# A change to a kernel

A Trainium2 kernel in Tile. Each change is traced through the code before it is run; then its result is given, and at the end why.

## The inputs

From the reference program:

~~~python
D_MODEL = 2048
BATCH = 1
SEQ = 256
DEPTH = 1
GRID_W = 64
CTX_LEN = 256
EPS = 1e-6
M_HEADS = 8
M_HEAD_DIM = 128
M_WIDTH = M_HEADS * M_HEAD_DIM
M_CHUNK = 128
CONV_K = 5
F_BIAS_LO = 3.0
F_BIAS_HI = 6.0
A_HEADS = 8
A_HALF_DIM = 64
A_V_DIM = 2 * A_HALF_DIM
A_WIDTH = A_HEADS * A_V_DIM
Q_BLOCK = 128
ROPE_BASE = 10000.0
P_HEADS = 8
N_KEYS = 128
N_EXPERTS = N_KEYS * N_KEYS
P_KEY_DIM = 256
P_TOPK = 16
TOKEN_BLOCK = 128
IN_SIZES = (M_WIDTH, M_WIDTH, M_WIDTH, M_WIDTH, 4 * M_HEADS, A_WIDTH, A_WIDTH, A_WIDTH, D_MODEL, D_MODEL)
P_IN = sum(IN_SIZES)
GATE_OFFSET = 4 * M_WIDTH
kernel_name = 'hybrid_mlstm_diffattn_peer_dit_layer'
_drawn_inputs = setup_inputs
def setup_inputs(seed: int = 0) -> dict:
    key = jax.random.key(seed)
    ks = jax.random.split(key, 24)
    f32 = jnp.float32
    D = D_MODEL
    def nrm(k, shape, scale):
        return jax.random.normal(k, shape, f32) * scale
    f_bias = np.zeros((P_IN,), np.float32)
    f_lin = np.linspace(F_BIAS_LO, F_BIAS_HI, M_HEADS, dtype=np.float32)
    f_bias[GATE_OFFSET + M_HEADS:GATE_OFFSET + 2 * M_HEADS] = f_lin
    f_bias[GATE_OFFSET + 3 * M_HEADS:GATE_OFFSET + 4 * M_HEADS] = f_lin
    return {
        'x': nrm(ks[0], (BATCH, SEQ, D), 1.0),
        'c': nrm(ks[1], (BATCH, D), 1.0),
        'ctx': nrm(ks[2], (BATCH, CTX_LEN, D), 1.0),
        'c_ctx': nrm(ks[3], (D,), 1.0),
        'w_mod': nrm(ks[4], (DEPTH, D, 6 * D), 0.5 * D ** -0.5),
        'b_mod': nrm(ks[5], (DEPTH, 6 * D), 0.02),
        'norm1_w': 1.0 + nrm(ks[6], (DEPTH, D), 0.02),
        'w_in': nrm(ks[7], (DEPTH, D, P_IN), D ** -0.5),
        'b_in': nrm(ks[8], (DEPTH, P_IN), 0.02) + jnp.asarray(f_bias),
        'conv_w': nrm(ks[9], (DEPTH, CONV_K, 2 * M_WIDTH), CONV_K ** -0.5),
        'conv_b': nrm(ks[10], (DEPTH, 2 * M_WIDTH), 0.02),
        'm_norm_w': 1.0 + nrm(ks[11], (DEPTH, M_HEADS, M_HEAD_DIM), 0.02),
        'lambdas': nrm(ks[12], (DEPTH, 4, A_HALF_DIM), 0.1),
        'a_norm_w': 1.0 + nrm(ks[13], (DEPTH, A_V_DIM), 0.02),
        'w_pa': nrm(ks[14], (DEPTH, M_WIDTH, D), M_WIDTH ** -0.5),
        'w_pb': nrm(ks[15], (DEPTH, A_WIDTH, D), A_WIDTH ** -0.5),
        'w_out': nrm(ks[16], (DEPTH, D, D), D ** -0.5),
        'norm2_w': 1.0 + nrm(ks[17], (DEPTH, D), 0.02),
        'w_pq': nrm(ks[18], (DEPTH, D, P_HEADS * P_KEY_DIM), D ** -0.5),
        'sub_keys': nrm(ks[19], (DEPTH, P_HEADS, 2, N_KEYS, P_KEY_DIM // 2), (P_KEY_DIM // 2) ** -0.5),
        'expert_u': nrm(ks[20], (DEPTH, N_EXPERTS, D), D ** -0.5),
        'expert_v': nrm(ks[21], (DEPTH, N_EXPERTS, D), (P_HEADS * P_TOPK) ** -0.5),
        'final_norm_w': 1.0 + nrm(ks[22], (D,), 0.02),
    }
def setup_inputs(seed=0):
    import zlib
    import numpy as np
    out = dict(_drawn_inputs(seed))
    spreads = {}
    factors = {'b_mod': 3.341,
     'norm1_w': 8.0,
     'conv_b': 30.315,
     'm_norm_w': 8.0,
     'lambdas': 7.283,
     'a_norm_w': 8.0,
     'norm2_w': 8.0,
     'w_pq': 3.797,
     'sub_keys': 3.756,
     'expert_u': 4.238,
     'expert_v': 3.782,
     'final_norm_w': 7.997}
    for name, (base, spread) in spreads.items():
        noise = np.random.default_rng([zlib.crc32(name.encode()), seed]).standard_normal(out[name].shape)
        drawn = base * np.exp(spread * noise) if base else spread * noise
        out[name] = jnp.asarray(drawn.astype(out[name].dtype))
    for name, factor in factors.items():
        out[name] = (out[name] * factor).astype(out[name].dtype)
    return out
~~~

## The kernel

This version passes the check below. Parts that the changes do not touch are left out, as marked.

~~~python
import math
from contextlib import ExitStack
import numpy as np
import concourse.bass as bass
import concourse.tile as tile
from concourse import mybir
import concourse._compat as _compat
def _quiet(msg, *args, **kwargs):
    pass
_compat.warn_once_per_call_stack = _quiet
_compat.log.warn_once_per_call_stack = _quiet
F32 = mybir.dt.float32
# ... lines 13 to 15 left out
U32 = mybir.dt.uint32
AF = mybir.ActivationFunctionType
OP = mybir.AluOpType
AX = mybir.AxisListType
PSUM = bass.MemoryType.PSUM
DRAM = bass.MemoryType.DRAM
P = 128
D = 2048
T = 256
KT = D // P
HEADS = 8
EPS = 1e-6
LAM_INIT = 0.8 - 0.6 * math.exp(-0.3 * 0)
M_SCALE = 128 ** -0.5
A_SCALE = 64 ** -0.5
NEG = -3.4028235e38
OFF = {"qm": 0, "km": 1024, "vm": 2048, "zm": 3072, "gm": 4096, "qa": 4128, "ka": 5152,
       "va": 6176, "ga": 7200, "gb": 9248}
COLS = {"qm": 1024, "km": 1024, "vm": 1024, "zm": 1024, "qa": 1024, "ka": 1024, "va": 1024,
# ... lines 35 to 40 stand in the diff
N_BLOCKS = sum(CAPS)
NOWHERE = N_BLOCKS * P
N_EXPERTS = P * P
LIST_ORDER = [(0, 0), (0, 1)] + [b for i in range(31) for b in ((0, i + 2), (1, i), (2, i))] + [
    (0, 33), (1, 31), (0, 34), (2, 31), (1, 32), (2, 32)]
def build(tc, a, dump=None):
    nc = tc.nc
    mm = nc.tensor.matmul
    dump = dump or {}
    def show(name, t, *i):
        if name in dump:
            nc.sync.dma_start(dump[name][i] if i else dump[name], t)
    cst = tc.alloc_tile_pool(name="cst", bufs=1)
    dr = tc.alloc_tile_pool(name="dr", bufs=1, space=DRAM)
    def col(shape, name, src=None, dt=F32):
        t = cst.tile(shape, dt, name=name)
        if src is not None:
            nc.gpsimd.dma_start(t, src)
        return t
    def load(src, pool, bufs, queue=nc.sync):
        r = pool.tile([P, 1024], F32, name="raw", tag="raw", bufs=bufs)
        queue.dma_start(r, src)
        return r
    rings = []
    def stage(src, ring=None):
        if ring is None:
            ring = rings.pop(0)
            rings.append(ring)
        pool, bufs = ring
        r = load(src, pool, bufs[0])
        h = pool.tile([P, 1024], F32R, name="hi", tag="hi", bufs=bufs[1])
        nc.scalar.copy(h, r)
        l = pool.tile([P, 1024], F32R, name="lo", tag="lo", bufs=bufs[2])
# ... lines 74 to 81 stand in the diff
                yield a["w_pb" if kp < 4 else "w_pa"][blk, kp % 4]
        for n in ("w_out", "w_pq"):
            for i in range(32):
                yield a[n][i // 8, i % 8]
        for i in range(2 * P):
            yield a["expert_u"][i // 2, i % 2]
        for i in range(N_LIST, P):
            for hf_ in range(2):
                yield a["expert_v"][i * P:(i + 1) * P, hf_ * 1024:(hf_ + 1) * 1024]
    ahead = []
    todo = pieces()
    look = [1]
    def take():
        while len(ahead) < look[0]:
            src = next(todo, None)
            ahead.append(None if src is None else stage(src))
        return ahead.pop(0)
    def row_to_all(dst, src, n):
        nc.gpsimd.dma_start(dst, bass.AP(tensor=src.tensor, offset=src.offset, ap=[[0, P], [1, n]]))
    def b3(t, n):
        return t.unsqueeze(2).to_broadcast([P, t.shape[1], n])
    ctc = col([P, 2, KT], "ctc")
    nc.sync.dma_start(ctc, a["c_cols"])
    ident = col([P, P], "ident")
# ... lines 106 to 112 stand in the diff
    nc.vector.memset(mhalf, -0.5)
    sf = col([P, KT, 2], "sf")
    mod2 = col([P, 2, KT], "mod2")
    iota = col([P, P], "iota")
    bic = col([P, 64], "bic")
# ... lines 118 to 123 stand in the diff
    def rstd(pool, ss, n, w, name):
        v = pool.tile([P, w], F32, name=name + "v", bufs=1)
        nc.vector.tensor_scalar(v, ss, 1.0 / n, EPS, op0=OP.mult, op1=OP.add)
        r = pool.tile([P, w], F32, name=name, bufs=1)
        nc.gpsimd.tensor_tensor(r, v, mhalf[:, :w], op=OP.pow)
        return r
    psA = tc.alloc_tile_pool(name="psA", bufs=4, space=PSUM)
    psM = tc.alloc_tile_pool(name="psM", bufs=4, space=PSUM)
    def acc_tile():
        return psA.tile([P, 512], F32, name="acc", tag="acc")
    def m_tile():
        return psM.tile([P, 512], F32, name="m", tag="m")
    gco = tc.alloc_tile_pool(name="gco", bufs=1, side="right")
    acol = gco.tile([P, 2, 40], F32, name="acol")
    ecol = gco.tile([P, 2, 40], F32, name="ecol")
    wcol = gco.tile([P, 2, 40], F32, name="wcol")
    mcol = gco.tile([P, 40], F32, name="mcol")
    mrow = gco.tile([40, T], F32, name="mrow")
    def brow_tile(row, blk):
        b = gco.tile([P, 512], F32, name="brow", tag="brow", bufs=2)
        row_to_all(b, a["b_in_rows"][row, blk * 512:(blk + 1) * 512], 512)
        return b
# ... lines 146 to 158 left out
    def step(q):
        while q:
# ... lines 161 to 165 left out
    def pump(rate, ahead=2, beside=0):
        for i, (q, r) in enumerate(((front, ahead), (back, rate), (side, beside))):
            credit[i] += r if q else 0
            while credit[i] > 0.99:
                credit[i] -= 1
                step(q)
    def weave(*gs):
        gs = list(gs)
        while gs:
# ... lines 175 to 180 left out
    def drain():
        while front or back:
            step(front)
            step(back)
    def token_part(acc, hl, kp, lhs, first, last):
        for ti in range(len(acc)):
            for k2 in range(2):
                for i, (sa, sb) in enumerate(PASS):
                    mm(acc[ti], lhsT=lhs(sa, ti, 2 * kp + k2), rhs=hl[sb][:, k2 * 512:(k2 + 1) * 512],
                       start=first and k2 == 0 and i == 0, stop=last and k2 == 1 and i == 2)
    def chan_part(acc, hl, kp, rhs, n, first, last):
        for c in range(4):
            for k2 in range(2):
                k = 2 * kp + k2
                for i, (sa, sb) in enumerate(PASS):
                    for g in range(n):
                        w = (c if n == 1 else g) % 2
                        mm(acc[c][:, g * T:(g + 1) * T],
                           lhsT=hl[sb][:, k2 * 512 + c * P:k2 * 512 + (c + 1) * P], rhs=rhs(sa, g, k),
                           start=first and k2 == 0 and i == 0 and w == 0,
                           stop=last and k2 == 1 and i == 2 and w == 1, skip_group_check=True)
    def h_lhs(s, t, k):
# ... lines 203 to 205 left out
        if g is not None:
            next(g)
            front.append(g)
    def token_block(lhs, n, done, *rate):
        acc = [acc_tile() for _ in range(n)]
        for kp in range(8):
            token_part(acc, take(), kp, lhs, kp == 0, kp == 7)
            pump(*rate)
        finish(done, acc)
    def half(acc, c):
        return acc[c // 2][:, (c % 2) * T:(c % 2 + 1) * T]
    def chan_block(nk, rhs, n, done, *rate):
        acc = [acc_tile() for _ in range(2 * n)]
        view = acc if n == 2 else [half(acc, c) for c in range(4)]
        for kp in range(nk):
            chan_part(view, take(), kp, rhs, n, kp == 0, kp == nk - 1)
            pump(*rate)
        finish(done, acc)
    stg = tc.alloc_tile_pool(name="stg", bufs=1)
# ... lines 225 to 236 stand in the diff
    gwp = st.tile([P, KT, 104], F32, name="gwp")
    nc.gpsimd.dma_start(gwp, a["w_gate"])
    gbias = cst.tile([104, 1], F32, name="gbias")
    nc.gpsimd.dma_start(gbias, a["gate_bias"])
    nc.gpsimd.dma_start(iota, a["iota"])
    nc.gpsimd.dma_start(bic, a["b_in_cols"])
    def tokens():
        for i in range(4):
            nc.sync.dma_start(xt[i], (a["x"] if i < 2 else a["ctx"])[(i % 2) * P:(i % 2 + 1) * P, :])
            yield
        for i in range(4):
            ss = st.tile([P, 1], F32, name=f"ss{i}")
            nc.scalar.activation(sq, xt[i], AF.Square, accum_out=ss)
            yield
            rs = rstd(st, ss, D, 1, f"rs{i}")
            nc.vector.tensor_scalar(xt[i], xt[i], rs, None, op0=OP.mult)
            yield
            for j in range(4):
                tp = m_tile()
                for k in range(4):
                    nc.tensor.transpose(tp[:, k * P:(k + 1) * P], xt[i][:, (4 * j + k) * P:(4 * j + k + 1) * P], ident)
                d = xt[i][:, j * 512:(j + 1) * 512]
# ... lines 259 to 270 stand in the diff
            mm(pc[:, 2 * s:2 * s + 2], lhsT=r4[:, s * P:(s + 1) * P], rhs=sel4, start=True, stop=True)
        m = mod1[k]
        for s in range(2):
            nc.vector.tensor_scalar(m[:, s, :], pc[:, 2 * s:2 * s + 2], b1c[:, s, k:k + 1], float(s),
                                    op0=OP.add, op1=OP.add)
        nc.vector.tensor_scalar(m[:, 1, :], m[:, 1, :], nwc[:, 0, k:k + 1], None, op0=OP.mult)
        yield
    def gate_part(k, hf):
        mm(g_ps[0:104, :], lhsT=gwp[:, k, :], rhs=hf, start=k == 0, stop=k == 15)
    hfs = []
    def h_chunk(k):
        mc = mod1[k]
        hf = st.tile([P, 512], F32, name="hf", tag="hf", bufs=2)
        for c in range(2):
            w = slice(c * T, (c + 1) * T)
            nc.scalar.activation(hf[:, w].rearrange("p (i t) -> p i t", i=2), x4[:, 2 * c:2 * c + 2, k * P:(k + 1) * P],
                                 AF.Identity, bias=mc[:, 0, c:c + 1], scale=mc[:, 1, c:c + 1])
        for c in range(2):
            w = slice(c * T, (c + 1) * T)
            nc.vector.tensor_copy(hT(0, c, k), hf[:, w])
            nc.gpsimd.tensor_tensor(hT(1, c, k), hf[:, w], hT(0, c, k).bitcast(F32), op=OP.subtract)
        hfs.append(hf)
        yield
        if k:
            gate_part(k - 1, hfs[k - 1])
        if k == KT - 1:
# ... lines 297 to 308 stand in the diff
            nc.gpsimd.dma_start(s_dram.rearrange("o (k p) -> (o k) p", p=P), crow)
# ... lines 310 to 331 stand in the diff
    stx.release()
    SLOT = HEADS * (P + 1)
    t4 = tc.alloc_tile_pool(name="t4", bufs=10, reuse_waits="tile")
    def slot(name):
        return t4.tile([P, SLOT], F32, name=name, tag="t4")
    def s8(t, n=P):
        return t[:, 0:HEADS * n].rearrange("p (h d) -> p h d", h=HEADS)
    vxc = [slot(f"vxc{i}") for i in range(2)]
    kcx = [slot(f"kcx{i}")[:, 0:1024] for i in range(2)]
    va = [slot(f"va{i}")[:, 0:1024] for i in range(4)]
    vxl = [slot(f"vxl{i}") for i in range(2)]
    vx = [s8(t, P + 1) for t in vxl + vxc]
    mid = tc.alloc_tile_pool(name="mid", bufs=1, reuse_waits="tile")
    cn = mid.tile([P, HEADS, 2, P + 1], F32, name="cn")
    kL = mid.tile([P, HEADS, T], F32, name="kL")
    rope = [mid.tile([P, T], F32, name=n) for n in ("cosT", "sinT")]
    cw = mid.tile([P, 5, 16], F32, name="cw")
    cb = mid.tile([P, 16], F32, name="cb")
    for t, n in ((cw, "conv_w_cols"), (cb, "conv_b_cols"), (rope[0], "cosT"), (rope[1], "sinT")):
        nc.gpsimd.dma_start(t, a[n])
    for t in vx:
        nc.gpsimd.memset(t[:, :, P:P + 1], 1.0)
    def vm_done(blk, b):
        def f(acc):
            for i in range(4):
                nc.vector.tensor_tensor(vx[i][:, 4 * blk:4 * blk + 4, 0:P],
                                        acc[i].rearrange("p (h d) -> p h d", h=4),
                                        b.rearrange("p (h d) -> p h d", h=4), op=OP.add)
        return f
    def va_done(blk):
        b = brow_tile(0, blk)
        def f(acc):
            for i in range(4):
# ... lines 365 to 370 stand in the diff
            part = mp.tile([P, 2, KT], F32, name="part", tag="part", bufs=1)
            bias = mp.tile([P, KT], F32, name="mbias", tag="mbias", bufs=1)
            nc.gpsimd.dma_start(bias, a["bmod_rest"][q])
            for h in range(2):
                cr = mp.tile([P, 1024], F32, name="cr", tag="cr", bufs=1)
                nc.gpsimd.dma_start(cr, s_dram[0:1, h * 1024:(h + 1) * 1024].to_broadcast([P, 1024]))
                for i in range(KT):
                    r = load(a["w_mod2"][q, h, i], mp, bufs, nc.gpsimd)
                    nc.vector.scalar_tensor_tensor(r, r, 1.0, cr, op0=OP.mult, op1=OP.mult,
                                                   accum_out=part[:, h, i:i + 1])
                    yield
            d = mod2[:, q] if q < 2 else bias
            nc.vector.tensor_tensor(part[:, 0], part[:, 0], part[:, 1], op=OP.add)
            nc.vector.tensor_tensor(d, part[:, 0], bias, op=OP.add)
            if q == 1:
                nc.vector.scalar_tensor_tensor(d, d, 1.0, nwc[:, 1], op0=OP.add, op1=OP.mult)
            if q > 1:
                pr = m_tile()
                nc.tensor.transpose(pr[0:KT, 0:P], d, ident)
                row = mp.tile([KT, P], F32, name="grow", tag="grow", bufs=1)
                nc.vector.tensor_copy(row, pr[0:KT, 0:P])
# ... lines 392 to 398 left out
    def gate_rows():
        gi, gf, lf, t1, cum = [t.rearrange("p n t -> p (n t)")[0:40, 0:512] for t in
                               [mp.tile([P, 2, T + 4], F32, name="xp", tag="xp", bufs=4) for _ in range(3)]
                               + [mp.tile([P, 2, T], F32, name="y", tag="y", bufs=2) for _ in range(2)]]
# ... lines 403 to 414 left out
        nc.vector.scalar_tensor_tensor(lf, gf, 0.0, t1, op0=OP.min, op1=OP.subtract)
        nc.vector.memset(cum, 0.0)
        nc.vector.memset(t1, 0.0)
        for c in range(2):
            for d in range(2):
                nc.vector.tensor_tensor_scan(seg(cum, c, d), seg(lf, c, d), seg(t1, c, d), 0.0, op0=OP.add, op1=OP.add)
# ... lines 421 to 424 left out
        nc.vector.tensor_tensor(lf, gi, cum, op=OP.subtract)
        nc.vector.tensor_scalar(t1[:, T:], lf[:, T:], sm[:, 0:1], None, op0=OP.add)
# ... lines 427 to 437 left out
        nc.vector.tensor_tensor(t1[:, 0:T], cum[:, 0:T], mrow, op=OP.add)
# ... lines 439 to 442 left out
        tp = m_tile()
# ... lines 444 to 449 left out
        tp = m_tile()
        mm(tp[:, 0:40], lhsT=ones[0:40, :], rhs=dg, start=True, stop=True)
# ... lines 452 to 454 left out
    pump(1)
# ... lines 456 to 464 left out
    def conv(pool, xp, ch, n, y=None):
        if y is None:
            y = pool.tile([P, n, T], F32, name="y", tag="y", bufs=2)
        nc.vector.tensor_scalar(y, xp[:, :, 0:T], cw[:, 0, ch:ch + 1], cb[:, ch:ch + 1], op0=OP.mult, op1=OP.add)
        for j in range(1, 5):
            nc.vector.scalar_tensor_tensor(y, xp[:, :, j:j + T], cw[:, j, ch:ch + 1], y, op0=OP.mult, op1=OP.add)
        return y
    def km_done(blk):
        def f(acc):
            xps = [conv_in(mp, acc[c], 2, bias_of("km", 4 * blk + c), 4) for c in range(4)]
            yield
            for c in range(4):
# ... lines 477 to 479 left out
                nc.scalar.activation(kL[:, h, :], y[:, 0], AF.Silu)
                nc.scalar.activation(y[:, 1], y[:, 1], AF.Silu)
                yield
                tp = m_tile()
                for s in range(2):
                    nc.tensor.transpose(tp[:, s * P:(s + 1) * P], y[:, 1, s * P:(s + 1) * P], ident)
                for s in range(2):
                    nc.scalar.copy(kcx[s][:, h * P:(h + 1) * P], tp[:, s * P:(s + 1) * P])
# ... lines 488 to 495 left out
    def rope_apply(dst, raw, rot):
# ... lines 497 to 500 left out
        nc.vector.tensor_tensor(dst, raw, rot, op=OP.add)
    def ka_done(blk):
        def f(acc):
# ... lines 504 to 509 left out
            for _ in range(2):
# ... lines 511 to 515 left out
    def ctx_state():
        for h in range(HEADS):
# ... lines 518 to 525 left out
            ps = m_tile()
            for d in range(2):
                for s in range(2):
                    mm(ps[:, d * 129:(d + 1) * 129], lhsT=kcx[s][:, h * P:(h + 1) * P], rhs=wvs[2 * d + s],
                       start=s == 0, stop=s == 1)
            nc.scalar.copy(cn[:, h].rearrange("p a b -> p (a b)"), ps[:, 0:258])
# ... lines 532 to 534 left out
    token_block(h_lhs, 4, vm_done(1, brow_tile(1, 1)), 3)
    for blk in range(2):
        chan_block(8, h_rhs, 2, km_done(blk), (2.2, 1.9)[blk], 1.7)
    token_block(h_lhs, 4, va_done(0), 1.9, 1.7)
    front.append(ctx_state())
    token_block(h_lhs, 4, va_done(1), 2.4, 2)
    drain()
    mp.release()
    kp_ = tc.alloc_tile_pool(name="kp", bufs=1, reuse_waits="tile")
    kA = kp_.tile([P, HEADS, 512], F32, name="kA")
    mp = tc.alloc_tile_pool(name="mq", bufs=1, reuse_waits="tile")
    back.append(mod_rest(mp, (1,), 3))
    for blk in range(2):
# ... lines 548 to 550 left out
    hcp.release()
    at = tc.alloc_tile_pool(name="at", bufs=1, side="right", reuse_waits="tile")
    qp = tc.alloc_tile_pool(name="qp", bufs=1, reuse_waits="tile")
    qA = qp.tile([P, HEADS, T], F32, name="qA")
    qL = qp.tile([P, HEADS, T], F32, name="qL")
    sso = at.tile([P, 16], F32, name="sso")
    def qa_done(blk):
        def f(acc):
            raw = at.tile([P, 4, T], F32, name="qraw", tag="qraw", bufs=1)
            for c in range(4):
                nc.scalar.activation(raw[:, c], half(acc, c), AF.Identity, bias=bias_of("qa", 4 * blk + c))
            rot = swapped(at, raw)
            for _ in range(2):
                yield
            for c in range(0, 4, 2):
                rope_apply(qA[:, 4 * blk + c:4 * blk + c + 2, :], raw[:, c:c + 2], rot[:, c:c + 2])
                yield
        return f
    for blk in range(2):
# ... lines 570 to 575 stand in the diff
    row_to_all(anw, a["a_norm_w"], P)
    nc.vector.tensor_scalar(anw, anw, 1.0 - LAM_INIT, None, op0=OP.mult)
    le = at.tile([P, 4], F32, name="le")
    for i in range(2):
        lp = at.tile([P, 64], F32, name="lp", tag="lp", bufs=1)
        nc.vector.tensor_tensor(lp, lamt[:, i * P:i * P + 64], lamt[:, i * P + 64:(i + 1) * P], op=OP.mult)
        nc.vector.reduce_sum(le[:, i:i + 1], lp, axis=AX.X)
    nc.scalar.activation(le[:, 0:2], le[:, 0:2], AF.Exp)
    nc.vector.tensor_tensor(le[:, 2:3], le[:, 1:2], le[:, 0:1], op=OP.subtract)
    nc.vector.tensor_scalar(le[:, 3:4], le[:, 2:3], -LAM_INIT, None, op0=OP.add)
    nlam = le[:, 3:4]
    def attention():
        its = [(h, qt) for h in range(HEADS) for qt in range(2)]
        live = {}
        parts = {}
        def split(h):
            k2 = at.tile([P, 2, 512], F32R, name="k2", tag=("qraw", "rot")[h % 2], bufs=1)
            q2 = at.tile([P, 2, T], F32R, name="q2", tag="q2", bufs=2)
            klo = at.tile([P, 512], F32R, name="klo", tag="klo", bufs=2)
            qlo = at.tile([P, T], F32R, name="qlo", tag="qlo", bufs=2)
            k, q = kA[:, h, :], qA[:, h, :]
            for m in range(2):
# ... lines 598 to 601 left out
                nc.gpsimd.tensor_tensor(klo[r], k[r], k2[r, m].bitcast(F32), op=OP.subtract)
                nc.gpsimd.tensor_tensor(qlo[r], q[r], q2[r, m].bitcast(F32), op=OP.subtract)
                nc.gpsimd.dma_start(q2[o, m], qlo[r])
            parts[h] = k2, klo, q2
        def scores(i):
# ... lines 607 to 610 left out
            for m in range(2):
                r = slice(m * 64, (m + 1) * 64)
                w = slice(qt * P, (qt + 1) * P)
                ps = m_tile()
                mm(ps, lhsT=q2[:, m, w], rhs=k2[:, m], start=True, stop=False)
                mm(ps, lhsT=q2[r, m, w], rhs=klo[r], start=False, stop=True)
                nc.vector.reduce_max(z[:, m:m + 1], ps, axis=AX.X)
                nc.vector.tensor_scalar(z[:, 2 + m:3 + m], z[:, m:m + 1], -A_SCALE, None, op0=OP.mult)
                p = at.tile([P, 512], F32, name="pr", tag="pr", bufs=4)
                nc.scalar.activation(p, ps, AF.Exp, bias=z[:, 2 + m:3 + m], scale=A_SCALE,
# ... lines 621 to 623 left out
        def mix(i):
# ... lines 625 to 627 left out
            nc.vector.scalar_tensor_tensor(pr[0], pr[0], z[:, 6:7], pr[1], op0=OP.mult, op1=OP.add)
            tp = m_tile()
# ... lines 630 to 632 left out
            nc.scalar.copy(aT, tp)
            live[i] = aT
        def values(i):
            h, qt = its[i]
            aT = live.pop(i)
            ps = m_tile()
            for j in range(4):
                mm(ps[:, 0:P], lhsT=aT[:, j * P:(j + 1) * P], rhs=va[j][:, h * P:(h + 1) * P],
                   start=j == 0, stop=j == 3)
            o = o_all[qt][:, h * P:(h + 1) * P]
            nc.vector.tensor_copy(o, ps[:, 0:P])
# ... lines 644 to 666 left out
    def mlstm():
        hm = [slot(f"hm{i}")[:, 0:1024] for i in range(2)]
        hm_of.extend(hm)
        show("kL", kL)
        show("qL", qL)
        live = {}
        def decay(h):
# ... lines 674 to 677 left out
            qk = m_tile()
            for s in range(2):
                mm(qk[:, s * T:(s + 1) * T], lhsT=kL[:, h, s * P:(s + 1) * P], rhs=qL[:, h, :], start=True, stop=True)
            qs = ml.tile([P, 2, T], F32, name="qs", tag="qs", bufs=2)
            dd = ml.tile([P, 2, 2, T], F32, name="dd", tag="dd", bufs=2)
            for d in range(2):
                g = d * 32 + h
                nc.scalar.activation(qs[:, d], mb[:, d * T:(d + 1) * T], AF.Exp, bias=mcol[:, g:g + 1], scale=-1.0)
                for s in range(2):
                    b = dd[:, d, s, s * P:(s + 1) * P]
                    nc.vector.tensor_scalar(b, mb[:, d * T + s * P:d * T + (s + 1) * P], acol[:, s, g:g + 1], 0.0,
                                            op0=OP.subtract, op1=OP.max)
# ... lines 690 to 706 left out
        def out(h, t):
            qs, dd, _ = live[h]
            nm = m_tile()
            for d in range(2):
                r = nm[:, d * 129:(d + 1) * 129]
                rows = [s for s in range(2) if (s <= t if d == 0 else s >= t)]
                mm(r, lhsT=qs[:, d, t * P:(t + 1) * P], rhs=cn[:, h, d, :], start=True, stop=False)
                for s in rows:
                    mm(r, lhsT=dd[:, d, s, t * P:(t + 1) * P], rhs=vx[s][:, h, :], start=False, stop=s == rows[-1])
# ... lines 716 to 722 left out
            nc.vector.scalar_tensor_tensor(o, nm[:, 129:129 + P], nd[:, 1:2], o, op0=OP.mult, op1=OP.add)
# ... lines 724 to 741 left out
        for t in range(2):
            nc.vector.tensor_tensor(s8(hm[t]), s8(hm[t]), b3(rsm[:, t * 8:(t + 1) * 8], P), op=OP.mult)
            zg = ml.tile([P, 1024], F32, name="zg", tag="dd", bufs=2)
            nc.scalar.activation(zg, zs[t], AF.Sigmoid)
# ... lines 746 to 753 left out
            yield
            for c in range(4):
                h = 4 * blk + c
                conv(at, xps[c], h, 1, qL[:, h:h + 1, :])
                yield
        return f
    def zm_done(blk):
        b = brow_tile(2, blk)
        def f(acc):
            for i in range(2):
                w = slice(blk * 512, (blk + 1) * 512)
                nc.vector.tensor_tensor(zs[i][:, w], acc[i], b, op=OP.add)
        return f
    def gate_done(dst, nm, blk, func):
        def f(acc):
            for c in range(4):
                i = 4 * blk + c
                nc.scalar.activation(dst[blk][:, c, :], half(acc, c), func, bias=bias_of(nm, i))
        return f
# ... lines 773 to 780 stand in the diff
    ssm = ml.tile([P, 16], F32, name="ssm")
    mr = tc.alloc_tile_pool(name="mr", bufs=1, reuse_waits="tile")
    side.append(mod_rest(mr, (3,), bufs=3))
    nc.scalar.activation(qL, qL, AF.Silu)
    back.append(mlstm())
    pump(1)
    ga4 = kA.rearrange("p a b -> p (a b)").rearrange("p (b c t) -> p b c t", b=4, c=4)
    ga = [ga4[:, b] for b in range(4)]
    for blk in range(4):
        chan_block(8, h_rhs, 1, gate_done(ga, "ga", blk, AF.Identity), 1, 2, 0.3)
    drain()
    ml.release()
    gb = [t[:, 4 * i:4 * i + 4, :] for t in (qA, qL) for i in range(2)]
    yx = tc.alloc_tile_pool(name="yx", bufs=1, reuse_waits="tile")
    def y_tile(i):
        if i < 6:
            return t4.tile([P, SLOT], F32R, name=f"yT{i}", tag="t4")[:, 0:1024].rearrange("p (k t) -> p k t", k=4)
        return yx.tile([P, 4, T], F32R, name=f"yT{i}")
    yT = [[[y_tile(4 * i + 2 * s + j) for j in range(2)] for s in range(2)] for i in range(2)]
    def branches():
        for i, src in enumerate((o_all, hm_of)):
            for c in range(0, 8, 2):
                tp = m_tile()
# ... lines 804 to 809 left out
                nc.scalar.copy(hi, tv)
                nc.vector.tensor_tensor(lo, tv, hi.bitcast(F32), op=OP.subtract)
# ... lines 812 to 818 left out
    for blk in range(4):
# ... lines 820 to 823 left out
    mgT = [mg.tile([P, KT, T], F32R, name=f"mgT{s}") for s in range(2)]
    for blk in range(4):
# ... lines 826 to 829 left out
        def pa_done(acc):
            for c in range(4):
# ... lines 832 to 834 left out
                nc.vector.tensor_tensor(g, g, gb[blk][:, c, :], op=OP.add)
                nc.scalar.copy(mgT[0][:, i, :], g)
                nc.vector.tensor_tensor(mgT[1][:, i, :], g, mgT[0][:, i, :].bitcast(F32), op=OP.subtract)
        chan_block(4, lambda s, g, k: yT[0][s][k // 4][:, k % 4, :], 1, pb_done, 0, 2, 0.6)
        chan_block(4, lambda s, g, k: yT[1][s][k // 4][:, k % 4, :], 1, pa_done, 0, 2, 0.6)
    while side:
# ... lines 841 to 844 left out
    h2 = [[h2p.tile([P, T], F32R, name=f"h2{s}_{k}") for k in range(KT)] for s in range(2)]
# ... lines 846 to 852 left out
    x1T = rp.tile([P, KT, T], F32, name="x1T")
    ss2 = rp.tile([P, 2, 5], F32, name="ss2")
    def out_done(blk):
        def f(acc):
            w = slice(blk * 512, (blk + 1) * 512)
            for t in range(2):
# ... lines 859 to 861 left out
                nc.vector.tensor_tensor(x, x, y, op=OP.add)
# ... lines 863 to 866 left out
                tp = m_tile()
                for c in range(4):
                    nc.tensor.transpose(tp[:, c * P:(c + 1) * P], xs[t][:, (4 * blk + c) * P:(4 * blk + c + 1) * P], ident)
                nc.scalar.copy(x1T[:, 4 * blk:4 * blk + 4, t * P:(t + 1) * P], tp.rearrange("p (c t) -> p c t", c=4))
        return f
    for blk in range(4):
        token_block(lambda s, t, k: mgT[s][:, k, t * P:(t + 1) * P], 2,
                    out_done(blk), 0)
    drain()
    rs_all = m_tile()
    nc.vector.reduce_sum(ss2[:, :, 4], ss2[:, :, 0:4], axis=AX.X)
    rs2 = rstd(rp, ss2[:, :, 4], D, 2, "rs2")
    for t in range(2):
        dg = rp.tile([P, P], F32, name=f"dg{t}")
        nc.vector.tensor_scalar(dg, ident, rs2[:, t:t + 1], None, op0=OP.mult)
        mm(rs_all[:, t * P:(t + 1) * P], lhsT=ones, rhs=dg, start=True, stop=True)
    for t in range(2):
        nc.sync.dma_start(x1_dram[t * P:(t + 1) * P, 1536:], xs[t][:, 1536:])
    for k in range(KT):
# ... lines 886 to 888 left out
        nc.vector.scalar_tensor_tensor(h2[1][k], x, mod2[:, 0, k:k + 1], h2[0][k].bitcast(F32),
                                       op0=OP.add, op1=OP.subtract)
# ... lines 891 to 906 left out
    for blk in range(4):
        def q_done(acc):
            for c in range(0, 4, 2):
                i = 4 * blk + c
                nc.scalar.copy(qT[:, i:i + 2, :], acc[c // 2].rearrange("p (a b) -> p a b", a=2))
# ... lines 912 to 915 left out
    psG = tc.alloc_tile_pool(name="psG", bufs=2, space=PSUM)
    psS = tc.alloc_tile_pool(name="psS", bufs=6, space=PSUM)
# ... lines 918 to 924 left out
    def retrieve(t):
        def scores(t, i):
            ps = psG.tile([P, 4, P], F32, name="g", tag="g")
            for ii in range(4):
                mm(ps[:, ii, :], lhsT=qT[:, i + ii, t * P:(t + 1) * P], rhs=skT[:, i + ii, :], start=True, stop=True)
            sc = tk.tile([P, 4, P], F32, name="sc", tag="sc", bufs=2)
            nc.scalar.copy(sc, ps)
# ... lines 932 to 949 left out
        for h in range(HEADS):
            cs = tk.tile([P, 16, 16], F32, name="cs", tag="cs", bufs=2)
            nc.gpsimd.tensor_tensor(cs, b3(tv4[:, h, 0, :], 16),
                                    tv4[:, h, 1, :].unsqueeze(1).to_broadcast([P, 16, 16]), op=OP.add)
# ... lines 954 to 957 left out
        nc.vector.tensor_tensor(e, gv, gv[:, :, 0:1].to_broadcast([P, HEADS, 16]), op=OP.subtract)
# ... lines 959 to 980 left out
        ps = psG.tile([P, 4, P], F32, name="g", tag="g")
        for i, src in enumerate((ii[0], ii[1], e)):
            nc.tensor.transpose(ps[:, i, :], src.rearrange("p h i -> p (h i)"), ident)
            nc.vector.tensor_copy(slots[i][:, t * P:(t + 1) * P], ps[:, i, :])
        yield
    def u_pair(i1, rate):
        ps = psS.tile([P, 2, T], F32, name="s", tag="s")
        for e in range(2):
            for hf_ in range(2):
                hl = take()
                for kk in range(8):
                    k = hf_ * 8 + kk
                    for i, (sa, sb) in enumerate(PASS):
                        mm(ps[:, e, :], lhsT=hl[sb][:, kk * P:(kk + 1) * P], rhs=h2[sa][k],
                           start=k == 0 and i == 0, stop=k == 15 and i == 2)
                pump(rate)
        return ps
# ... lines 998 to 1001 left out
    def gate_map(t):
        for q in range(0, P, 4):
            ps = psG.tile([P, 4, P], F32, name="g", tag="g")
            for i in range(4):
# ... lines 1006 to 1010 left out
                mm(ps[:, i, :], lhsT=o1, rhs=o2, start=True, stop=True)
            nc.scalar.copy(gates[:, :, q:q + 4], ps.rearrange("p t i -> p i t"))
# ... lines 1013 to 1020 left out
    def lists():
        ls = tc.alloc_tile_pool(name="ls", bufs=1, side="right", reuse_waits="tile")
# ... lines 1023 to 1030 left out
        nc.vector.tensor_scalar(t0[:, 0:1], number[:, 0:1], 1.0, None, op0=OP.add)
        nc.vector.tensor_scalar(number, iota[:, 0:N_LIST], float(P), t0[:, 0:1], op0=OP.mult, op1=OP.add)
# ... lines 1033 to 1037 left out
        for c in range(2):
            nc.vector.tensor_tensor(kind[:, 1 + c], uses[:, c], kind[:, 0], op=OP.subtract)
        flat = kind.rearrange("p c i -> p (c i)")
        pre, tot = (psG.tile([P, 4, P], F32, name="g", tag="g").rearrange("p a b -> p (a b)")[:, 0:3 * N_LIST]
                    for _ in range(2))
        mm(pre, lhsT=tri, rhs=flat, start=True, stop=True)
        mm(tot, lhsT=ones, rhs=flat, start=True, stop=True)
# ... lines 1045 to 1049 left out
        for c in range(3):
            nc.vector.tensor_tensor_scan(rank[:, c], tot[:, c * N_LIST:(c + 1) * N_LIST], put[:, c], 0.0,
                                         op0=OP.add, op1=OP.add)
        nc.vector.tensor_tensor(rf, rf, tot, op=OP.subtract)
        nc.vector.tensor_tensor(rf, rf, pre, op=OP.add)
# ... lines 1055 to 1057 left out
        for c in range(3):
            nc.vector.scalar_tensor_tensor(put[:, c], rank[:, c], float(CAPS[c] * P), kind[:, c],
                                           op0=OP.is_lt, op1=OP.mult)
            nc.vector.scalar_tensor_tensor(rank[:, c], rank[:, c], float(BASE[c] * P - NOWHERE), put[:, c],
                                           op0=OP.add, op1=OP.mult)
        nc.vector.tensor_tensor(pf, flat, pf, op=OP.subtract)
        for d, x in ((over, put), (place, rank)):
            nc.vector.tensor_tensor(d, x[:, 0], x[:, 1], op=OP.add)
            nc.vector.tensor_tensor(d, d, x[:, 2], op=OP.add)
        nc.gpsimd.dma_start(over_dram, over)
        yield
        nc.vector.tensor_scalar(place, place, float(NOWHERE), None, op0=OP.add)
        placei = ls.tile([P, 2, N_LIST], I32, name="placei")
        hl = ls.tile([P, 2, N_LIST], F32, name="hl")
# ... lines 1072 to 1074 left out
        nc.vector.tensor_copy(hl, placei)
        yield
        ps = psG.tile([P, 4, P], F32, name="g", tag="g")
        for i in range(N_LIST):
            o1 = gm.tile([P, P], F32, name="o1", tag="o1", bufs=4)
            nc.gpsimd.tensor_scalar(o1, iota, hl[:, 1, i:i + 1], None, op0=OP.is_equal)
            o2 = gm.tile([P, P], F32, name="o2", tag="o2", bufs=4)
            nc.vector.tensor_scalar(o2[:, 0:N_BLOCKS], iota[:, 0:N_BLOCKS], hl[:, 0, i:i + 1], number[:, i:i + 1],
                                    op0=OP.is_equal, op1=OP.mult)
            mm(ps[:, 0, 0:N_BLOCKS], lhsT=o1, rhs=o2[:, 0:N_BLOCKS], start=i == 0, stop=i == N_LIST - 1)
            if i % 4 == 3:
                yield
        mm(ps[:, 1, 0:N_LIST], lhsT=ones, rhs=over, start=True, stop=True)
        nc.vector.reduce_sum(t0[:, 0:1], ps[:, 1, 0:N_LIST], axis=AX.X)
# ... lines 1089 to 1091 left out
        nc.vector.tensor_scalar(e, ps[:, 0, 0:N_BLOCKS], -1.0, None, op0=OP.add)
        nc.vector.tensor_scalar(hole, e, 0.0, float(N_EXPERTS + 1), op0=OP.is_lt, op1=OP.mult)
        nc.vector.tensor_tensor(hole, hole, e, op=OP.add)
# ... lines 1095 to 1099 left out
    def plan():
        yield from retrieve(0)
        for _ in weave(gate_map(0), retrieve(1)):
# ... lines 1103 to 1112 left out
    pump(1)
    for i1 in range(0, P, 2):
        ps = u_pair(i1, 0.9)
        if i1 >= N_LIST:
            nc.scalar.activation(act_tail[:, i1 - N_LIST:i1 - N_LIST + 2, :], ps, AF.Gelu)
            continue
        act = gm.tile([P, 2, T], F32, name="act", tag="act", bufs=2)
        nc.scalar.activation(act, ps, AF.Gelu)
# ... lines 1121 to 1139 left out
    def split(raw):
        h = stg.tile([P, 1024], F32R, name="hi", tag="hi", bufs=3)
        nc.scalar.copy(h, raw)
        l = stg.tile([P, 1024], F32R, name="lo", tag="lo", bufs=3)
        nc.vector.tensor_tensor(l, raw, h.bitcast(F32), op=OP.subtract)
# ... lines 1145 to 1155 left out
    def halves(src, n, name, bufs):
        r = [av.tile([P, n], F32R, name=f"{name}{s}", tag=f"{name}{s}", bufs=bufs) for s in range(2)]
        nc.scalar.copy(r[0], src)
        nc.vector.tensor_tensor(r[1], src, r[0].bitcast(F32), op=OP.subtract)
        return r
    def v_part(hl, ins, t, hf_, first=False, last=False, cs=(0, 1)):
        for i, (sa, sb) in enumerate(PASS):
            for c in cs:
                mm(out_acc[t][hf_ * 2 + c], lhsT=ins[sa], rhs=hl[sb][:, c * 512:(c + 1) * 512],
                   start=first and i == 0, stop=last and i == 2, skip_group_check=True)
    look[0] = 3
    for e in range(P - N_LIST):
        ins = halves(act_tail[:, e, :], T, "d", 2)
        for hf_ in range(2):
            hl = take()
            for t in range(2):
                v_part(hl, [x[:, t * P:(t + 1) * P] for x in ins], t, hf_, first=e == 0)
# ... lines 1173 to 1204 left out
    for n in range(N_LAST):
        raw, ins = next_list(n + 2)
        for hf_ in range(2):
            hl = split(raw[:, hf_ * 1024:(hf_ + 1) * 1024])
            for t in ins:
                v_part(hl, ins[t], t, hf_)
    fn = tc.alloc_tile_pool(name="fn", bufs=1, reuse_waits="tile")
    s4 = fn.tile([P, 2, 5], F32, name="s4")
    def residual(t, c):
# ... lines 1214 to 1217 left out
        nc.vector.tensor_tensor(x, x, y, op=OP.add)
# ... lines 1219 to 1235 left out
    (k0, _), (k1, _), (k2, _) = LIST_ORDER[N_LAST:]
# ... lines 1237 to 1242 left out
    for hf_ in range(2):
        hls = [split(r[:, hf_ * 1024:(hf_ + 1) * 1024]) for r in (r0, r2)]
        for c in range(2):
            for hl, ins, last in zip(hls, (i0, i2), (False, True)):
                v_part(hl, ins[1], 1, hf_, last=last, cs=(c,))
# ... lines 1248 to 1251 left out
    for p in (fn, av, fin, psV, vst, *held, tkr, stg, cst, dr):
        p.release()
def lay_out(inputs):
    g = {k: np.asarray(v) for k, v in inputs.items()}
    f = np.float32
# ... lines 1257 to 1259 left out
    r["c_cols"] = np.stack([g["c"][0], g["c_ctx"]]).reshape(2, KT, P).transpose(2, 0, 1)
    wm = g["w_mod"][0]
    r["w_mod1"] = wm[:, :4096].reshape(4, 4, P, 2, KT, P).transpose(4, 0, 2, 1, 3, 5).reshape(KT, 4, P, 1024)
    wm2 = wm[:, 4096:].reshape(2, 1024, 4, KT, P).transpose(2, 0, 3, 4, 1)
# ... lines 1264 to 1266 left out
    r["bmod_rest"] = bm[[3, 4, 2, 5]].reshape(4, KT, P).transpose(0, 2, 1)
    r["c_row"] = g["c"].reshape(KT, P)
    r["bmod_cols"] = bm[:2].reshape(2, KT, P).transpose(2, 0, 1)
    r["norm_cols"] = np.stack([g["norm1_w"][0], g["norm2_w"][0]]).reshape(2, KT, P).transpose(2, 0, 1)
    w = g["w_in"][0]
    r["w_in"] = np.stack([w[:, OFF[n] + b * 512:OFF[n] + (b + 1) * 512].reshape(8, 2, P, 512).transpose(0, 2, 1, 3)
                          .reshape(8, P, 1024) for n, b in BLOCKS])
    b = g["b_in"][0]
    r["w_gate"] = np.zeros((P, KT, 104), f)
    r["gate_bias"] = np.zeros((104, 1), f)
    for i, at in ((0, 0), (2, 32), (1, 64), (3, 96)):
        c = 4096 + 8 * i
        r["w_gate"][:, :, at:at + 8] = w[:, c:c + 8].reshape(KT, P, 8).transpose(1, 0, 2)
        r["gate_bias"][at:at + 8, 0] = b[c:c + 8]
    r["b_in_rows"] = np.stack([b[OFF[n]:OFF[n] + 1024] for n in ("va", "vm", "zm")])
    r["b_in_cols"] = np.concatenate([b[OFF[n]:OFF[n] + COLS[n]].reshape(-1, P) for n in
                                     ("qm", "km", "qa", "ka", "ga", "gb")]).T
    r["conv_w_cols"] = g["conv_w"][0].reshape(5, 16, P).transpose(2, 0, 1)
    r["conv_b_cols"] = g["conv_b"][0].reshape(16, P).T
    r["m_norm_w"] = g["m_norm_w"][0].reshape(1024)
    r["lambdas"] = g["lambdas"][0].reshape(256)
    r["a_norm_w"] = g["a_norm_w"][0]
    for n in ("w_pa", "w_pb", "w_out", "w_pq"):
        m = g[n][0]
        k = m.shape[0] // 256
        r[n] = m.reshape(k, 2, P, 4, 512).transpose(3, 0, 2, 1, 4).reshape(4, k, P, 1024)
    r["sub_keys"] = g["sub_keys"][0].reshape(16, P, P).transpose(2, 0, 1)
    r["expert_u"] = g["expert_u"][0].reshape(P, P, 2, 8, P).transpose(0, 2, 4, 3, 1).reshape(P, 2, P, 1024)
    r["expert_v"] = g["expert_v"][0]
# ... lines 1296 to 1302 stand in the diff
    r["cosT"] = np.tile(np.cos(ang).astype(f).T, (4, 1))
    sin = np.sin(ang).astype(f).T
    r["sinT"] = np.concatenate([-sin, sin, -sin, sin])
    return {k: np.ascontiguousarray(v) for k, v in r.items()}
def kernel(**inputs):
    import concourse.bacc as bacc
    from concourse.bass_utils import run_bass_kernel_spmd
    arrays = lay_out(inputs)
    nc = bacc.Bacc("TRN2", target_bir_lowering=False, num_devices=1)
    a = {k: nc.dram_tensor(k, v.shape, mybir.dt.from_np(v.dtype), kind="ExternalInput").ap() for k, v in arrays.items()}
    a["out"] = nc.dram_tensor("out", (T, D), F32, kind="ExternalOutput").ap()
    with tile.TileContext(nc, schedule_with_timeline_sim=True) as tc:
        build(tc, a)
    r = run_bass_kernel_spmd(nc, [arrays], core_ids=[0])
    return r.results[0]["out"].reshape(1, T, D)
~~~

## The check

Each version is built for the chip and then run in the instruction-level simulator with its race detector on. The run must end, and the outputs must be finite and agree with the reference within bounds. A version can fail by a data race, a semaphore race, a deadlock, NaN or inf, wrong values, a read of memory that it has not written, or a refusal by the build. The simulator fills memory that was never written with NaN and refuses most reads of bytes that still belong to an earlier tile. Tile gives a tile its slot at its first write; tiles of one tag take their slots in the order in which the code first writes them, while other ready work may be reordered; a deadlock over slots is found when the kernel is built.

## Change 1, to the kernel above

~~~diff
--- before.py
+++ after.py
@@ -35,6 +35,7 @@
         "ga": 2048, "gb": 2048}
 BLOCKS = [(n, b) for n in ("vm", "km", "va", "ka", "qa", "qm", "zm", "ga", "gb")
           for b in range(COLS[n] // 512)]
+FIRST = (("vm", 0), ("zm", 0))
 N_LIST = P - 4
 CAPS = (35, 33, 33)
 BASE = (0, 35, 68)
@@ -74,8 +75,12 @@
         nc.vector.tensor_tensor(l, r, h.bitcast(F32), op=OP.subtract)
         return h, l
     def pieces():
+        first = [BLOCKS.index(b) for b in FIRST]
+        for kp in range(8):
+            for i in first:
+                yield a["w_in"][i, kp]
         for i in range(len(BLOCKS)):
-            for kp in range(8):
+            for kp in range(8 if i not in first else 0):
                 yield a["w_in"][i, kp]
         for blk in range(4):
             for kp in range(8):
@@ -106,7 +111,7 @@
     nc.sync.dma_start(ident, a["ident"])
     b1c = col([P, 2, KT], "b1c", a["bmod_cols"])
     nwc = col([P, 2, KT], "nwc", a["norm_cols"])
-    sel4 = col([4, 2], "sel4", a["sel4"])
+    sel4 = col([P, 2], "sel4", a["sel4"])
     ones = col([P, P], "ones")
     nc.vector.memset(ones, 1.0)
     mhalf = col([P, 16], "mhalf")
@@ -118,6 +123,7 @@
     g_dram = dr.tile([2, KT, P], F32, name="g_dram")
     s_dram = dr.tile([1, D], F32, name="s_dram")
     m_dram = dr.tile([40, T], F32, name="m_dram")
+    z_dram = dr.tile([T, 512], F32, name="z_dram")
     x1_dram = dr.tile([T, D], F32, name="x1_dram")
     ag_dram = [dr.tile([N_EXPERTS + P, 2 * P], F32, name=f"ag{t}_dram") for t in range(2)]
     over_dram = dr.tile([P, N_LIST], F32, name="over_dram")
@@ -225,12 +231,12 @@
     STG = stg, (3, 3, 3)
     rings.append(STG)
     stx = tc.alloc_tile_pool(name="stx", bufs=1)
+    MOD_BUFS = 11
     st = tc.alloc_tile_pool(name="st", bufs=1)
     nc.scalar.activation(sf, ctc.rearrange("p s k -> p k s"), AF.Silu)
-    s1 = st.tile([P, KT, P], F32R, name="s1")
-    nc.vector.memset(s1.bitcast(F32), 0.0)
-    nc.scalar.copy(s1[:, :, 0:2], sf)
-    nc.vector.tensor_tensor(s1[:, :, 2:4], sf, s1[:, :, 0:2].bitcast(F32), op=OP.subtract)
+    s1 = st.tile([P, KT, 32], F32, name="s1")
+    nc.vector.memset(s1, 0.0)
+    nc.vector.tensor_copy(s1[:, :, 0:2], sf)
     x4 = st.tile([P, 4, D], F32, name="x4")
     xt = [x4[:, i, :] for i in range(4)]
     sq = st.tile([P, D], mybir.dt.bfloat16, name="sq")
@@ -259,12 +265,13 @@
                 (nc.vector.tensor_copy if j % 2 else nc.scalar.copy)(d, tp)
                 yield
     vm_brow = brow_tile(1, 0)
+    zm_brow = brow_tile(2, 0)
     vm_acc = [acc_tile() for _ in range(4)]
     g_ps = m_tile()
     mod1 = {}
     def mod_evac(k, ps):
-        r4 = st.tile([4, T], F32, name="r4", tag="r4", bufs=2)
-        nc.vector.tensor_copy(r4, ps[0:4, 0:T])
+        r4 = st.tile([P, T], F32, name="r4", tag="r4", bufs=2)
+        nc.vector.tensor_copy(r4, ps[:, 0:T])
         yield
         pc = m_tile()
         for s in range(2):
@@ -297,12 +304,20 @@
             yield
             gate_part(k, hf)
         yield
-    VM_AT = [(2 * j + 2, 2) for j in range(6)]
+    zm_acc = []
+    def first_part(j):
+        (vm_part, zm_part)[j % 2](j // 2)
     def vm_part(kp):
         token_part(vm_acc, take(), kp, h_lhs, kp == 0, kp == 7)
+    def zm_part(kp):
+        if kp == 0:
+            zm_acc.extend(m_tile() for _ in range(2))
+        token_part(zm_acc, take(), kp, h_lhs, kp == 0, kp == 7)
     back.append(tokens())
+    part = 0
+    ready = [0]
     for k in range(KT):
-        if k == 3:
+        if k == 4:
             crow = st.tile([KT, P], F32, name="crow")
             nc.gpsimd.dma_start(crow, a["c_row"])
             nc.scalar.activation(crow, crow, AF.Silu)
@@ -310,22 +325,25 @@
         mod1[k] = st.tile([P, 2, 2], F32, name="mc", tag="mc", bufs=4)
         ps = m_tile()
         for kp in range(4):
-            hl = stage(a["w_mod1"][k, kp], (stx, (4, 3, 3)) if kp % 2 else STG)
+            w = load(a["w_mod1"][k, kp], stx, MOD_BUFS)
             for k4 in range(4):
-                for b in range(2):
-                    mm(ps[:, 0:T], lhsT=s1[:, 4 * kp + k4, :], rhs=hl[b][:, k4 * T:(k4 + 1) * T],
-                       start=kp == 0 and k4 == 0 and b == 0, stop=kp == 3 and k4 == 3 and b == 1)
-            pump(4 if k < 2 else 1)
-            if (k, kp) in VM_AT:
-                vm_part(VM_AT.index((k, kp)))
+                mm(ps[32 * k4:32 * k4 + 32, 0:T], lhsT=s1[:, 4 * kp + k4, :], rhs=w[:, k4 * T:(k4 + 1) * T],
+                   start=kp == 0, stop=kp == 3, skip_group_check=True)
+            pump(2 if k < 6 else 1)
+            if kp % 2:
+                if part // 2 * 2 + 1 < ready[0]:
+                    first_part(part)
+                    part += 1
+                ready[0] = len(hfs)
         g = mod_evac(k, ps)
         next(g)
         front.append(g)
         back.append(h_chunk(k))
-    look[0] = 2
-    for kp, n in ((6, 3), (7, 2)):
-        vm_part(kp)
-        pump(n)
+        look[0] = 2
+    while part < 16:
+        first_part(part)
+        part += 1
+        pump(2)
     look[0] = 3
     drain()
     st.release()
@@ -365,6 +383,10 @@
                 nc.vector.tensor_tensor(va[i][:, blk * 512:(blk + 1) * 512], acc[i], b, op=OP.add)
         return f
     vm_done(0, vm_brow)(vm_acc)
+    early = kL.rearrange("p h t -> p (h t)")[:, 0:1024].rearrange("p (i d) -> p i d", i=2)
+    for i in range(2):
+        nc.vector.tensor_tensor(early[:, i], zm_acc[i], zm_brow, op=OP.add)
+        nc.gpsimd.dma_start(z_dram[i * P:(i + 1) * P, :], early[:, i])
     mp = tc.alloc_tile_pool(name="mp", bufs=1, reuse_waits="tile")
     def mod_rest(mp, qs, bufs=4):
         for q in qs:
@@ -570,6 +592,8 @@
         chan_block(8, h_rhs, 1, qa_done(blk), 2)
     o_all = [slot(f"o{i}")[:, 0:1024] for i in range(2)]
     zs = [slot(f"zs{i}")[:, 0:1024] for i in range(2)]
+    for i in range(2):
+        nc.gpsimd.dma_start(zs[i][:, 0:512], z_dram[i * P:(i + 1) * P, :])
     lamt = at.tile([P, 256], F32, name="lamt")
     row_to_all(lamt, a["lambdas"], 256)
     anw = at.tile([P, P], F32, name="anw")
@@ -773,8 +797,7 @@
     back.append(attention())
     for blk in range(2):
         chan_block(8, h_rhs, 1, qm_done(blk), 2)
-    for blk in range(2):
-        token_block(h_lhs, 2, zm_done(blk), 2)
+    token_block(h_lhs, 2, zm_done(1), 2)
     drain()
     at.release()
     ml = tc.alloc_tile_pool(name="ml", bufs=1, side="right", reuse_waits="tile")
@@ -1296,7 +1319,7 @@
     r["final_norm_w"] = g["final_norm_w"]
     r["ident"] = np.eye(P, dtype=f)
     r["iota"] = np.tile(np.arange(P, dtype=f), (P, 1))
-    r["sel4"] = np.array([[1, 0], [0, 1], [1, 0], [0, 1]], f)
+    r["sel4"] = np.tile(np.eye(32, 2, dtype=f), (4, 1))
     inv = (f(10000.0) ** (-np.arange(0, 32, 2, dtype=f) / f(32))).astype(f)
     t = np.arange(T)
     ang = np.concatenate([(t // 64).astype(f)[:, None] * inv, (t % 64).astype(f)[:, None] * inv], axis=1)
~~~

### Trace

1. Hunks in order:
- `FIRST`: new list of two blocks.
- `pieces()`: alternates `vm` block 0 and `zm` block 0 over kp 0..7, then skips both later.
- `sel4`: [4,2] becomes [P,2].
- `z_dram`: new DRAM tile [256,512].
- `s1`: F32R [P,16,128] becomes F32 [P,16,32], no low half; `MOD_BUFS = 11`.
- `zm_brow`: second `brow` slot; `r4` becomes [P,T].
- `VM_AT` is replaced by `first_part`, `zm_part`, `part` and `ready`; `zm_acc` takes two `m` banks.
- The k loop uses plain fp32 loads, four column tiles per bank, `pump(2 if k < 6 else 1)` and guarded `first_part`; a tail `while part < 16` follows.
- `early` in `kL` goes to `z_dram` and later back into `zs`.
- `zm_done(0)` is dropped; the host's `sel4` is new.

2. Weight order. Before the first tail block, `take()` yields vm kp0, zm kp0, vm kp1, and so on. `first_part(j)` calls `(vm_part, zm_part)[j % 2](j // 2)`: j=0 is vm 0, j=1 is zm 0, j=15 is zm 7. The pairing matches. The remaining `BLOCKS` loop gives `8 if i not in first else 0`, so the later consumers, `vm_done(1, ...)`, then km, va, ka, qa, qm and `zm_done(1)`, stay aligned.

3. Modulation matmul. `s1[:, 4*kp+k4, :]` is 128 rows by 32 columns, and the output is `ps[32*k4:32*k4+32, 0:T]`. Does `start=kp == 0` on one quadrant wipe another's sum? The Trainium skill's PSUM page limits the clear to the bank times the quadrants written, and each quadrant has its own group of four. The column position follows the output start partition, 0/32/64/96. All 128 partitions of `ps` are written before `nc.vector.tensor_copy(r4, ps[:, 0:T])`.

4. `sel4` is `np.tile(np.eye(32, 2), (4, 1))`: ones at rows 0, 32, 64, 96 in column 0 and 1, 33, 65, 97 in column 1. Contracting `r4` with it adds the four k4 partial sums for each of the two conditions. Columns 2..31 of `s1` are zero from the memset. The values are right.

5. Space. Before, `stx` held 4+3+3 = 10 tiles of 4 KiB; now 11, so +4096 bytes. `s1` goes from 8192 to 2048 bytes, so −6144. The region shrinks by 2048 bytes.

6. PSUM slots of tag `m`, four banks. `g_ps` and two `zm_acc` tiles are held, leaving one. In code order `ps` of k is first written at kp=0, then the pump writes `pc` of k−1. Is that a cycle? The rest of `ps(k)` needs only loads and `s1`, not `pc(k-1)`; it can be scheduled ahead, `r4` has two slots, and the copy to `r4` frees the bank. It closes only through reordering, so it costs time rather than a cycle.

7. Is each hT chunk written before the part that reads it? `h_chunk(k)` is appended to `back` at the end of trip k and runs only in `pump`. `tokens()` has 4 + 4·6 = 28 yields. At two steps per pump, k=0..2 use 24, and k=3 kp0, kp1 use the last four. The `step` body is partly left out; one generator advance per step is assumed.

8. Early trips. k=3 kp2 runs `h_chunk(0)`, kp3 `h_chunk(1)`: `len(hfs)` = 2, then `ready` = 2. k=4 kp0 and kp1 run chunks 2 and 3: at kp1 part 0 tests 1 < 2, runs, and `ready` = 4; at kp3 part 1 runs. At k=5, kp1 runs part 2 (3 < 4) and kp3 part 3; `ready` = 5.

9. Middle trips. At k=6 kp0 `len(hfs)` = 6; kp1 tests part 4 as 5 < 5, no, then `ready` = 6; kp3 runs part 4. k=7 kp1 runs part 5, kp3 tests 7 < 7, no. At k=8 kp1 it is 7 < 7 again, then `ready` = 8, and kp3 runs part 6. The pattern is part 2j at k=2j+2 kp3 and part 2j+1 at k=2j+3 kp1.

10. Last trips. k=14 kp3: part 12 tests 13 < 14 and runs. k=15 kp1: part 13 runs, and `ready` = 15. k=15 kp3: part 14 tests 15 < 15, no. The loop ends with `part` = 14 and `len(hfs)` = 15. Only now does `back.append(h_chunk(k))` append chunk 15.

11. The tail is `while part < 16: first_part(part); part += 1; pump(2)`. Its first call is `first_part(14)`, i.e. `vm_part(7)`, with no pump before it. `token_part` reads `lhs(sa, ti, 2 * kp + k2)` for chunks 14 and 15. Chunk 15's only writers, `nc.vector.tensor_copy(hT(0, c, k), hf[:, w])` and the `nc.gpsimd.tensor_tensor(hT(1, c, k), ...)` beside it, are traced in the following `pump(2)`. The removed code ran `vm_part(6)` and `pump(3)` before `vm_part(7)`, which traced chunk 15 in between.

12. Does a different step count save it? Only `part` ≤ 13 at the loop's end would. The guard is tried twice per trip while one part per trip is needed, and `back` gets four steps per trip for two or three, so any early lag is recovered well before k=14. Tile derives dependencies from the traced order: this read precedes the write, so the later write is made to wait for the read and no semaphore orders it the other way. The body of `h_lhs` is left out; what is printed gives no sign that it advances `back`.

13. Remaining places. `early` lies in `kL[:, 0:4]` and is stored to `z_dram` before `km_done` overwrites it; Tile's write-after-read dependency orders this. `zs[i][:, 0:512]` is reloaded from `z_dram`, and `zm_done(1)` fills 512..1023. `zm_brow` and `vm_brow` occupy the two `brow` slots and are consumed before `brow_tile(1, 1)`.

14. Weighing: the one fault found is fixed by trace order and occurs on every schedule: `vm_part(7)` takes chunk 15 of hT before anything has written it. The bytes are NaN-filled, so a NaN output is the secondary reading. The expected first failure is the read of unwritten memory.

Verdict before the run: it reads memory that it has not written, or goes out of bounds (chance of passing: 5 in 100).

### Result

The version read memory that it had not written, or went out of bounds.

~~~text
RuntimeError: Attempt to read data for sbuf tensor hL03_109 (id: 25) accessed memory that's uninitialized
~~~

## Trying a fix

Step 11 found this fault: with part = 14 and 15 entries in hfs, the tail runs vm_part(7) before h_chunk(15) is traced. The message's hL03_109 (id: 25) is likely the high-half tile holding chunks 12 to 15 of the first tokens. A repair must trace chunk 15 before part 14.

~~~diff
--- before.py
+++ after.py
@@ -341,4 +341,6 @@
         back.append(h_chunk(k))
         look[0] = 2
+    while len(hfs) < KT:
+        pump(2)
     while part < 16:
         first_part(part)
~~~

The new loop ends only when all 16 chunks are in hfs, and each append follows the chunk's writes, so parts 14 and 15 read traced data. Parts 0 to 13 keep their guard. One pump should suffice; it takes the front queue first, so mod1[15] precedes its use. No tile is added. The remaining risk is a fault further on that the first one hid, in the m banks or the z_dram round trip. Chance of passing: 83 in 100.

The patched version passed the check.

The pass confirms that tracing chunk 15 ahead of part 14 is enough for this check; the patched version was not run on a chip. It cures the fault: the read now follows both writes in the trace. What `hL03_109` holds was a guess at left-out lines, and no run shows it. The patch keeps every part of the change and gives up only the place of part 14 ahead of chunk 15's work. The `m` banks and the `z_dram` round trip passed only together with the rest.

## Why change 1 failed

The deciding rule is Tile's: dependencies follow traced order, so a read traced first never waits for the write. Before the change, `pump(n)` with n = 3 stood between `vm_part(6)` and `vm_part(7)` and traced chunk 15 there. The loop's own guard, `part // 2 * 2 + 1 < ready[0]`, was not repeated in the tail. A chip would presumably multiply whatever SBUF held there and give wrong results (inferred, not run).

The trace in hindsight. The forecast was right, by the true cause. Step 11 decided it, resting on steps 9 and 10. Step 7 assumed one generator advance per `step`, and step 12 that `h_lhs` does not advance `back`; both bodies are left out, and the results fit both. Step 14's open alternatives, NaN output or build refusal, are settled: the read itself is refused. Step 6's finding that the slots form no cycle is borne out, as the patched version was built and passed.

To carry over. When a guarded interleaving ends in an unguarded tail, carry the counters to the last trip and check that the producer appended there is traced before the first consumer in the tail that reads its output, not just after it.
